# A change to a kernel

A Trainium2 kernel in raw Bass. Each change is traced through the code before it is run; then its result is given, and at the end why.

## The inputs

From the reference program:

~~~python
D_MODEL = 2048
BATCH = 1
SEQ = 256
DEPTH = 1
DEC_BATCH = 8
DEC_SEQ = 1
PAST_LEN = 2048
PAGE_SIZE = 128
D_MIX = D_MODEL
W_LRU = D_MIX // 2
W_SSD = D_MIX - W_LRU
LRU_HEADS = 16
LRU_BLOCK = W_LRU // LRU_HEADS
LRU_C = 8.0
SSD_HEAD_DIM = 64
SSD_HEADS = W_SSD // SSD_HEAD_DIM
SSD_GROUPS = 2
SSD_HPG = SSD_HEADS // SSD_GROUPS
SSD_STATE = 128
SSD_CHUNK = 128
CONV_W = 4
SSD_CONV_DIM = W_SSD + 2 * SSD_GROUPS * SSD_STATE
IN_COLS = 2 * W_LRU + W_SSD + SSD_CONV_DIM + SSD_HEADS
D_FF = 5632
N_MOD = 9
EPS = 1e-6
kernel_name = "hymba_style_rglru_ssd_macaron_decoder_step"
~~~

The reference program's inputs, by name, type and shape:

~~~text
x_prompt: float32 [1, 256, 2048]
x_sample: float32 [8, 1, 2048]
c_prompt: float32 [1, 2048]
c_sample: float32 [8, 2048]
state_lru_h: float32 [1, 8, 1024]
state_lru_conv: float32 [1, 8, 3, 1024]
state_ssm: float32 [1, 8, 16, 64, 128]
state_ssd_conv: float32 [1, 8, 3, 1536]
w_ada: float32 [1, 2048, 18432]
b_ada: float32 [1, 18432]
g_ffn1: float32 [1, 2048]
w_up1: float32 [1, 2048, 11264]
w_down1: float32 [1, 5632, 2048]
g_mix: float32 [1, 2048]
w_in: float32 [1, 2048, 4624]
lru_conv_w: float32 [1, 4, 1024]
lru_conv_b: float32 [1, 1024]
lru_wa: float32 [1, 16, 64, 64]
lru_ba: float32 [1, 1024]
lru_wi: float32 [1, 16, 64, 64]
lru_bi: float32 [1, 1024]
lru_lambda: float32 [1, 1024]
ssd_conv_w: float32 [1, 4, 1536]
ssd_conv_b: float32 [1, 1536]
ssd_dt_bias: float32 [1, 16]
ssd_A_log: float32 [1, 16]
ssd_D: float32 [1, 16]
ssd_norm_g: float32 [1, 1024]
w_out: float32 [1, 2048, 2048]
g_ffn2: float32 [1, 2048]
w_up2: float32 [1, 2048, 11264]
w_down2: float32 [1, 5632, 2048]
w_ada_f: float32 [2048, 4096]
b_ada_f: float32 [4096]
g_final: float32 [2048]
~~~

## The kernel

This version passes the check below. Parts that the changes do not touch are left out, as marked.

~~~python
from contextlib import ExitStack, contextmanager
import concourse.bass as bass
from concourse import mybir
F32 = mybir.dt.float32
F32R = mybir.dt.float32r
ALU = mybir.AluOpType
ACT = mybir.ActivationFunctionType
AX_X = mybir.AxisListType.X
P = 128
D = 2048
KD = D // P
NT = 256
NB = 8
COLS = NT + NB
FF = 5632
KF = FF // P
NCHUNK = 2
# ... lines 18 to 21 left out
KW = W // P
NHEAD = 16
# ... lines 24 to 32 left out
COUT = CPAD - (CW - 1)
SAMP0 = CW - 1 + NT
SH1, SC1, G1, SH2, SC2, G2, SH3, SC3, G3, SHF, SCF = range(11)
# ... lines 36 to 40 left out
S_Z = S_LRU + KW // 2
S_OUT = S_Z + KW // 4
S_FF2 = S_OUT + KD // 4
S_END = S_FF2 + NCHUNK * (UPS + DNS)
PIECES = {
# ... lines 46 to 61 left out
    at, copies, row = {}, [], 0
    for name, n in blocks:
        at[name] = row
# ... lines 65 to 72 left out
ROW_AT, ROW_COPIES, ROW_TILES, ROWS = packed(blocks_of_rows())
C_TILES = -(-(9 * KD) // P)
# ... lines 75 to 79 left out
N_ROWB = -(-(ROW_TILES - C_TILES) // 4)
OTHER_ROWS = 16 * (len([c for c in ROW_COPIES if c[2] >= C_TILES]) + 3)
OUT_AT, OUT_COPIES, OUT_TILES, OUT_ROWS = packed(OUT_BLOCKS)
class Chain:
    def __init__(self, eng, sem):
        self.eng, self.sem, self.n = eng, sem, 0
    def add(self, ins):
        ins.then_inc(self.sem, 1)
        self.n = self.n + 1
        return self.n
    def wait(self, n=None):
        self.eng.wait_ge(self.sem, self.n if n is None else n)
    def link(self, ins):
        self.add(ins)
        self.wait()
    @contextmanager
    def loop(self, lo, hi, links):
        base = self.n
# ... lines 98 to 101 left out
def build(nc, ins, outs):
    with ExitStack() as ctx:
        def sb(name, shape, dt=F32):
            return ctx.enter_context(nc.sbuf_tensor(name, shape, dt))
        def sem(name):
            return ctx.enter_context(nc.semaphore(name))
        x = sb("x", [P, KD, COLS])
        h_hi = sb("h_hi", [P, KD, COLS], F32R)
        h_lo = sb("h_lo", [P, KD, COLS], F32R)
        raw = sb("raw", [P, 4, 2 * PIECE])
        w_hi = sb("w_hi", [P, 4, PIECE], F32R)
        w_lo = sb("w_lo", [P, 4, PIECE], F32R)
        small = sb("small", [P, ROW_TILES * P])
        mods = sb("mods", [P, 11, KD, 9])
        gain = sb("gain", [P, KD, 9])
        gate = sb("gate", [P, KD, 9])
        ident = sb("ident", [P, P])
        tri = sb("tri", [P, P])
# ... lines 120 to 125 stand in the diff
        part2 = sb("part2", [P, 2, COLS])
        samp = sb("samp", [P, KD, NB])
        silu_g = sb("silu_g", [P, 2, COLS])
        ntile = sb("ntile", [P, 4, NT])
        heads_row = sb("heads_row", [1, 3 * NHEAD])
        heads = sb("heads", [P, 3, NHEAD])
        outcol = sb("outcol", [P, OUT_TILES * P])
        base = nc.sbuf_base
        base = -(-base // 64) * 64
        room = nc.sbuf_usable_end - base
        def layout(entries):
            at, made = base, []
            for name, shape, dt in entries:
                made.append(nc.alloc_sbuf_tensor_at(name, shape, dt, offset=at))
                size = 4
                for n in shape[1:]:
# ... lines 142 to 154 stand in the diff
            ("yrows", [P, 2, D], F32), ("ysrow", [P, P], F32)])
        (xbc, out_l, cin, cfull, cval, xdt, xdec, btok, cbm, s0, s0t, state, spread_b, spread_c,
         gates_w, th, rec, dA, spt, sp2, sp3, sp4, lam2, half_b, exp_a, cst, decl, tot, cdf, dfeat,
         dts_f, dcs_f, xsdt, zs) = layout([
            ("xbc", [P, KX, COLS], F32),
            ("out_l", [P, KW, COLS], F32),
            ("cin", [P, 2, 2, CPAD], F32), ("cfull", [P, 2, COUT], F32),
            ("cval", [P, 2, COLS], F32),
            ("xdt", [P, W], F32), ("xdec", [P, W], F32), ("btok", [P, 2, P], F32),
# ... lines 164 to 178 left out
        dtq = part2[:, 0, :]
        dexp = sumsq[0:NB, :, 0:P].rearrange("p a (b h) -> p a b h", h=NHEAD)
        outrow = xdt[:, 0:OUT_TILES * P].rearrange("p (a n) -> p a n", n=P)
        dmat = xdec[:, 0:4 * P].rearrange("p (r j n) -> p r j n", r=2, j=2)
        cexp = xdec[:, 4 * P:6 * P].rearrange("p (j n) -> p j n", j=2)
        main = ctx.enter_context(nc.psum_tensor("main", [P, 4, 512], F32))
        b4, b5, b6, b7 = (ctx.enter_context(nc.psum_tensor(f"b{n}", [P, 512], F32))
# ... lines 186 to 191 stand in the diff
        ada_used, ada_copied = sem("ada_used"), sem("ada_copied")
        ada_turned, mod_ready = sem("ada_turned"), sem("mod_ready")
        act_ready = sem("act_ready")
        consts_ready = sem("consts_ready")
        c_rows, x_rows, other_rows = sem("c_rows"), sem("x_rows"), sem("other_rows")
        rows_turned, rows_placed, c_ready = sem("rows_turned"), sem("rows_placed"), sem("c_ready")
        heads_spread, heads_ready = sem("heads_spread"), sem("heads_ready")
        sumsq_ready, sumsq_spread, std_ready = sem("sumsq_ready"), sem("sumsq_spread"), sem("std_ready")
        aff_ready, hhi_ready, h_ready = sem("aff_ready"), sem("hhi_ready"), sem("h_ready")
        act_chain, dve_chain, pool_chain = sem("act_chain"), sem("dve_chain"), sem("pool_chain")
        dt_turned, cs_spread, dt_exp, dA_ready = sem("dt_turned"), sem("cs_spread"), sem("dt_exp"), sem("dA_ready")
        abs_ready, decl_sub, decl_ready, dexp_ready = sem("abs_ready"), sem("decl_sub"), sem("decl_ready"), sem("dexp_ready")
        samp_spread, samp_placed = sem("samp_spread"), sem("samp_placed")
        mix_init, gates_zero, gates_in = sem("mix_init"), sem("gates_zero"), sem("gates_in")
        hist_ready, captured = sem("hist_ready"), sem("captured")
        conv0_ready, conv_ready, xbc_ready = sem("conv0_ready"), sem("conv_ready"), sem("xbc_ready")
        prep_turned, prep_done = sem("prep_turned"), sem("prep_done")
        st_made, st_placed = sem("st_made"), sem("st_placed")
        bc_made, d_ready, e_ready, cexp_raw, m_ready = (sem(n) for n in (
            "bc_made", "d_ready", "e_ready", "cexp_raw", "m_ready"))
        y_made, y_placed = sem("y_made"), sem("y_placed")
        gate_made, gate_taken, decay_tanh, decay_ready, sqrt_ready, hl_ready, out_l_ready, ix_ready = (
            sem(n) for n in ("gate_made", "gate_taken", "decay_tanh", "decay_ready", "sqrt_ready",
# ... lines 215 to 228 left out
        w_ada = ins["w_ada"][0].rearrange("(k p) n -> p k n", p=P)
# ... lines 230 to 232 left out
        def rows_of(name):
            a = ins[name]
            flat = {1: "a -> (a)", 2: "a b -> (a b)", 3: "a b c -> (a b c)",
                    4: "a b c d -> (a b c d)"}[len(a.shape)]
            return (a if len(a.shape) == 1 else a.rearrange(flat)).rearrange("(r p) -> r p", p=P)
        def smallcol(name, n, at=0):
            return small[:, ROW_AT[name] + at:ROW_AT[name] + at + n]
        g_of = {n: smallcol(n, KD) for n in ("g_ffn1", "g_mix", "g_ffn2", "g_final")}
        plan = []
# ... lines 242 to 256 left out
        s, e, o, vec = ffn_plan(0, 0, 0, 0, 2, (2, 2), (1, 1))
# ... lines 258 to 260 left out
        for what, n, first in (("xbc", S_LRU - S_XBC, S_XBC), ("lru", S_Z - S_LRU, S_LRU),
                               ("z", S_OUT - S_Z, S_Z), ("out", S_FF2 - S_OUT, S_OUT)):
            for t in range(n):
                plan.append((what, first + t, 1, 1, None, e, o, t))
                e, o = e + 1, o + 1
        s, e, o, vec = ffn_plan(1, S_FF2, e, o, vec, (1, 2), (0, 0))
        assert s == S_END and vec == 11
# ... lines 268 to 273 stand in the diff
            n = seg[2]
            lo, hi = int(peel_first), n - int(peel_last)
            for i in range(min(lo, n)):
# ... lines 277 to 279 left out
            elif hi > lo:
# ... lines 281 to 288 left out
        def at_step(seg, i, k):
            kind, s0_, _, per, _, e0, o0, _ = seg
# ... lines 291 to 298 left out
        def unit_source(seg, i, k, j):
            kind, _, _, per, _, _, _, what = seg
            if kind == "up":
                f, c, at = what
                col = i * (per * PAIR) + ((c * UPS + at + k) * PAIR + (0 if j < 2 else FF))
                return w_up[f][:, 8 * (j % 2):8 * (j % 2) + 8, bass.ds(col, PAIR)]
            if kind == "down":
                f, c, at = what
# ... lines 307 to 316 left out
        def raw_piece(m, kind):
            n, wide = PIECES[kind][m], WIDE[kind]
            first = PIECES[kind][m - 1] if m % 2 else 0
# ... lines 320 to 328 left out
        def cin_filled(idx):
            _, par, before = pair_of_conv(idx)
            return drained[par], before + 1
        def conv_params(idx, j):
            if idx < 6:
                t = 2 * idx + j
# ... lines 335 to 340 stand in the diff
        block = ctx.enter_context(nc.Block())
        @block.sync
        def _(sp):
            def ada_load(a, vec, k):
                if not isinstance(a, int) or a >= 2:
                    sp.wait_ge(ada_used, a - 1)
                if isinstance(vec, int) and vec >= SHF:
                    src = w_ada_f[:, k, (vec - SHF) * D:(vec - SHF + 1) * D]
                elif isinstance(vec, int):
                    src = w_ada[:, k, vec * D:(vec + 1) * D]
# ... lines 351 to 359 stand in the diff
                for i, _ in turns(sp, seg, peel_first=s_first == 0 or dynamic_f, peel_last=dynamic_f):
                    for k in range(per):
                        s = at_step(seg, i, k)[0]
                        for j in range(4):
                            if not isinstance(s, int) or s >= 1:
                                sp.wait_ge(lo_done, s * 8 + (2 * j - 6))
                            wide = WIDE[PIECE_KIND[kind]]
                            nk = sum(PIECES[PIECE_KIND[kind]][2 * j:2 * j + 2])
                            dst = raw[:, j, 0:nk * wide].rearrange("p (k n) -> p k n", n=wide)
                            sp.dma_start(dst, unit_source(seg, i, k, j)).then_inc(w_landed[j], 16)
                            if vec0 is not None:
                                vec = i + vec0
                                if j == 0 and k == 0 and what[0] == 1 and what[2] == 0:
                                    sp.wait_ge(h_ready, 3 * KD)
                                ada_load(vec * KD + 4 * k + j, vec, 4 * k + j)
            for q in range(4):
                sp.wait_ge(y_rows_even, q + 1)
                sp.wait_ge(y_rows_odd, q + 1)
                sp.dma_start(outs["y_prompt"][0].rearrange("(c p) n -> p c n", p=P)[:, :, q * 512:(q + 1) * 512],
                             yrows[:, :, q * 512:(q + 1) * 512]).then_inc(stored, 16)
            sp.wait_ge(y_rows_even, 5)
# ... lines 381 to 386 left out
        def _(pool):
# ... lines 388 to 395 left out
            pool.affine_select(out=tri[:, :], in_=ones[:, :], compare_op=ALU.is_ge, fill=0.0,
                               base=0, pattern=[[1, P]], channel_multiplier=-1).then_inc(consts_ready, 1)
# ... lines 398 to 442 left out
            def capture_h(q):
# ... lines 444 to 446 left out
                dst = outcol[:, OUT_AT["lru_h_sample"]:OUT_AT["lru_h_sample"] + NB * KW].rearrange(
# ... lines 448 to 460 left out
        def _(act):
            ch = Chain(act, act_chain)
            A = nc.scalar.activation
            def hi_piece(s, m, kind):
                v = s * 8 + m
                act.wait_ge(w_landed[m // 2], s * 16 + 16)
                if not isinstance(v, int) or v >= 4:
                    act.wait_ge(piece_used, v - 3)
                A(split_view(w_hi, m, kind), raw_piece(m, kind), ACT.Copy).then_inc(hi_done, 1)
            def pieces_ahead(s, j, kind, nxt):
                for m in (2 * j + 3, 2 * j + 4):
                    if m < 8:
                        hi_piece(s, m, kind)
                    elif nxt is not None:
                        hi_piece(s + 1, m - 8, nxt)
            def ada_copy(vec):
                act.wait_ge(ada_used, vec * KD + KD)
                A(ada_sum[:, :], b4[:, :], ACT.Copy).then_inc(ada_copied, 1)
# ... lines 479 to 507 stand in the diff
            def conv_first(idx):
                step, par, before = pair_of_conv(idx)
                r = idx % 2
                act.wait_ge(piece_used, 8 * step + (8 if par else 4))
# ... lines 512 to 517 left out
                A(windows(r)[:, :, :, CW - 1], main[:, 2 * par:2 * par + 2, NT:COLS], ACT.Copy).then_inc(drained[par], 1)
# ... lines 519 to 526 left out
            def xbc_silu(idx):
                act.wait_ge(conv_ready, 2 * (idx + 1))
                A(xbc[:, 2 * idx:2 * idx + 2, :], cval[:, :, :], ACT.Silu).then_inc(xbc_ready, 1)
# ... lines 530 to 556 left out
            def act_tasks(kind, t, j):
# ... lines 558 to 616 left out
                if (kind == "lru" and j == 0 and t) or (kind == "z" and u == 0):
                    q = t - 1 if kind == "lru" else 3
                    act.wait_ge(piece_used, 8 * (S_LRU + q) + 8)
                    if q:
                        act.wait_ge(out_l_ready, q)
                    A(gel[:, :, :], main[:, 2:4, 0:COLS], ACT.Gelu_apprx_tanh).then_inc(drained[1], 1)
                    act.wait_ge(decay_ready, q + 1)
                    A(th[:, 0, :, :], th[:, 0, :, :], ACT.Sqrt).then_inc(sqrt_ready, 1)
                if kind == "lru" and j < 2:
                    spread_copy(2 * t + j, (spread_b, spread_c)[j][:, :, :])
                if kind == "z" and j in (1, 3):
                    p_, par = 2 * t + j // 2, j // 2
                    act.wait_ge(piece_used, 8 * (S_Z + t) + (8 if par else 4))
                    act.wait_ge(out_l_ready, 4)
                    if p_:
# ... lines 632 to 646 stand in the diff
                        act.wait_ge(out_rows_ready, 1)
                        for name, r, tile, at, m in OUT_COPIES:
                            dst = outs[name].rearrange({3: "a b c -> (a b c)", 4: "a b c d -> (a b c d)"}[
                                len(outs[name].shape)]).rearrange("(r p) -> r p", p=P)
                            act.dma_start(dst[r:r + m, :], outrow[at:at + m, tile, :]).then_inc(stored, 16)
# ... lines 652 to 654 left out
                if kind == "out" and u == 15:
                    norm_std(4, D)
                    norm_hi(SH3, 2 * 17 + KW)
            up_done = 0
# ... lines 659 to 664 stand in the diff
                        follows = nxt if last and k == per - 1 else PIECE_KIND[kind]
                        for j in range(4):
                            pieces_ahead(s, j, PIECE_KIND[kind], follows)
                            if kind == "up" and j == 1:
                                act.wait_ge(piece_used, s * 8 + 4)
                                act.wait_ge(drained[1], o_)
                                A(silu_g[:, :, :], main[:, 0:2, 0:COLS], ACT.Silu).then_inc(drained[0], 1)
                            if kind not in ("up", "down"):
                                act_tasks(kind, what or 0, j)
                    if vec0 is not None:
                        ada_copy(i + vec0)
                if kind == "down" and what[0] == 0 and what[1] == 1 and plan[n + 1][0] == "dt":
# ... lines 677 to 683 stand in the diff
            act.wait_ge(y_turned, KW + 1)
            A(ysrow[:, :], b7[:, 0:P], ACT.Copy).then_inc(y_rows_even, 1)
        @block.vector
        def _(dve):
            ch = Chain(dve, dve_chain)
            TT, TS, STT = dve.tensor_tensor, dve.tensor_scalar, dve.scalar_tensor_tensor
            def lo_piece(s, m, kind):
                v = s * 8 + m
                dve.wait_ge(hi_done, v + 1)
                TT(split_view(w_lo, m, kind), raw_piece(m, kind),
                   split_view(w_hi, m, kind).bitcast(F32), ALU.subtract).then_inc(lo_done, 1)
# ... lines 695 to 700 left out
            def mod_place(vec):
                dve.wait_ge(ada_turned, vec + 1)
                src = b4[:, :].rearrange("p (q j r) -> p q j r", q=4, j=4)[:, :, :, 0:9]
                dst = mods[:, bass.ds(vec, 1), :, :].rearrange("p a (j q) r -> p (a q) j r", q=4)
                bias = small[:, bass.ds(vec * KD + ROW_AT["b_ada"], KD)].rearrange(
                    "p (j q) -> p q j", q=4).unsqueeze(3).to_broadcast([P, 4, 4, 9])
                for q in range(4):
                    ins_ = TT(dst[:, q, :, :], src[:, q, :, :], bias[:, q, :, :], ALU.add)
                ins_.then_inc(mod_ready, 1)
            def make_gain(vec, name):
                dve.wait_ge(mod_ready, vec + 1)
                ch.link(STT(gain[:, :, :], mods[:, vec, :, :], 1.0,
                            g_of[name].unsqueeze(2).to_broadcast([P, KD, 9]), ALU.add, ALU.mult))
# ... lines 714 to 730 stand in the diff
                    if k >= 4:
# ... lines 732 to 739 stand in the diff
                    if k in inserts:
                        lo_piece(0, inserts[k], "full")
                lo(KD - 2)
                lo(KD - 1)
            def add_branch(s, par, before, n0, squares):
                dve.wait_ge(piece_used, s)
                ps = main[:, 2 * par:2 * par + 2, :]
                ch.add(TT(part[:, :, 0:NT], ps[:, :, 0:NT],
# ... lines 748 to 751 left out
                xs = x[:, bass.ds(n0, 2), :]
                ch.link(TT(xs, xs, part[:, :, :], ALU.add))
                if squares:
                    ch.link(TT(part2[:, :, :], xs, xs, ALU.mult))
                    ch.link(TT(sumsq[:, :, :], sumsq[:, :, :], part2[:, :, :], ALU.add))
            def place(b):
                bank = (b5, b6)[b % 2]
# ... lines 759 to 769 stand in the diff
            dve.wait_ge(rows_placed, 1 + N_ROWB + KD // 2)
            ch.link(dve.tensor_copy(x[:, :, NT:COLS], smallcol("x_sample", NB * KD).rearrange("p (b k) -> p k b", k=KD)))
            dve.wait_ge(heads_spread, 1)
            ch.link(dve.tensor_copy(heads[:, :, :], b7[:, 0:3 * NHEAD].rearrange("p (a h) -> p a h", a=3)))
            ch.link(dve.memset(sumsq[:, :, :], 0.0))
            for k in range(0, KD, 2):
# ... lines 776 to 778 left out
                else:
                    TT(sumsq[:, :, :], sumsq[:, :, :], part2[:, :, :], ALU.add).then_inc(sumsq_ready, 1)
# ... lines 781 to 784 left out
            def conv_taps(idx):
# ... lines 786 to 791 left out
                for w in (1, 2):
                    for j in range(2):
# ... lines 794 to 796 left out
                        tap, _ = conv_params(idx, j)
                        mark = ch.add(STT(cfull[:, j, :], cin[:, r, j, w:w + COUT], tap(w),
# ... lines 799 to 801 left out
                for j in range(2):
                    tap, _ = conv_params(idx, j)
# ... lines 804 to 858 left out
            def dve_tasks(kind, t, j, s, o_, e_):
# ... lines 860 to 945 left out
                if (kind == "lru" and t) or kind == "z":
                    q = t - 1 if kind == "lru" else 3
                    if j == 1 and (kind == "lru" or t == 0):
# ... lines 949 to 959 left out
                        TT(out_l[:, 2 * q:2 * q + 2, :], gel[:, :, :], rec[:, :, :], ALU.mult).then_inc(out_l_ready, 1)
                if kind == "lru" and u or kind == "z" and u == 0:
                    sum_item(u - 1 if kind == "lru" else 15)
                if kind == "lru" and j == 3:
# ... lines 964 to 969 left out
                    TS(aa[:, :, :], rec[:, :, :], 2.0, -1.0, ALU.mult, ALU.add).then_inc(decay_ready, 1)
                    STT(th[:, 1, :, :], th[:, 1, :, :], 1.0, cval[:, :, :], ALU.add, ALU.mult).then_inc(ix_ready, 1)
                if kind == "z" and j in (1, 3):
# ... lines 973 to 977 left out
                    dve.wait_ge(y_placed, 8 + 2 * p_ + 2)
                    v = xbc[:, 2 * p_:2 * p_ + 2, 0:NT]
                    dve.tensor_copy(zs[:, 2 * p_:2 * p_ + 2, :], silu_g[:, :, NT:COLS])
                    TT(v, v, silu_g[:, :, 0:NT], ALU.mult).then_inc(sz_ready, 1)
                    dve.wait_ge(sz_ready, p_ + 1)
# ... lines 983 to 988 stand in the diff
                    ch.link(TT(ys, ys, samp[:, 0:KW, :], ALU.add))
                    ch.link(TT(ys, ys, zs[:, :, :], ALU.mult))
# ... lines 991 to 999 stand in the diff
                        if k < KW:
                            STT(xbc[:, k, :], xbc[:, k, :], smallcol("ssd_norm_g", 1, k), rstd[:, :],
                                ALU.mult, ALU.mult).then_inc(aff_ready, 1)
                        if k:
                            dve.wait_ge(hhi_ready, 2 * 17 + KW + k)
                            TT(h_lo[:, KW + k - 1, :], xbc[:, k - 1, :], h_hi[:, KW + k - 1, :].bitcast(F32),
                               ALU.subtract).then_inc(h_ready, 1)
# ... lines 1007 to 1015 left out
            for n, seg in enumerate(plan):
                kind, s_first, count, per, vec0, _, _, what = seg
# ... lines 1018 to 1030 left out
                for i, last in turns(dve, seg, peel_first=n == 0, peel_last=differs(n), chain=ch, links=links):
                    for k in range(per):
                        s, e_, o_, par = at_step(seg, i, k)
                        follows = nxt if last and k == per - 1 else PIECE_KIND[kind]
                        for j in range(4):
                            pieces_ahead(s, j, PIECE_KIND[kind], follows)
                            if kind == "up" and j == 3:
                                f, c, at = what
                                pair = i * per + (at + k)
                                done = i * per + (at + k + NCHUNK * UPS * f + UPS * c)
                                dve.wait_ge(piece_used, s * 8 + 8)
# ... lines 1042 to 1048 left out
                                TT(act_lo[:, bass.ds(pair * 2, 2), :], part[:, :, :], hi.bitcast(F32),
                                   ALU.subtract).then_inc(act_ready, 1)
# ... lines 1051 to 1053 left out
                            if kind not in ("up", "down"):
                                dve_tasks(kind, what or 0, j, s, o_, e_)
                    if vec0 is not None:
                        mod_place(i + vec0)
                if kind == "down" and squares and (n + 1 == len(plan) or plan[n + 1][0] != "down"):
                    dve.memset(part2[:, 0, 0:1], 0.0).then_inc(sumsq_ready, 1)
                    if what[0] == 0:
# ... lines 1061 to 1067 stand in the diff
                dve.wait_ge(y_turned, q + 1)
                dve.tensor_copy(yrows[:, :, q * PAIR:(q + 1) * PAIR],
                                main[:, q % 4, :].rearrange("p (c n) -> p c n", c=2)).then_inc(y_rows_odd, 1)
# ... lines 1071 to 1097 stand in the diff
                pe.wait_ge(ada_copied, vec + 1)
                for q in range(4):
                    last = turn(b4[:, q * P:(q + 1) * P], ada_sum[:, q * P:(q + 1) * P])
                last.then_inc(ada_turned, 1)
            def sumsq_total(n):
                pe.wait_ge(sumsq_ready, n)
                MM(b6[:, 0:COLS], ones[:, :], sumsq[:, 0, :], start=True, stop=False)
                MM(b6[:, 0:COLS], ones[:, :], sumsq[:, 1, :], start=False, stop=True).then_inc(sumsq_spread, 1)
            def piece(s, m, kind, par, h_base=None, act_base=None, before=None, in_act=False):
# ... lines 1107 to 1111 left out
                at = sum(group[:m % 4 if kind == "full" else m])
                total = sum(group)
                for kk in range(PIECES[kind][m]):
                    k = at + kk
                    if h_base is not None:
                        pe.wait_ge(h_ready, h_base + k + 1)
# ... lines 1118 to 1120 left out
                    for half in range(wide // P):
# ... lines 1122 to 1126 left out
                        last = MM(out, wl, hi[:, k, :], start=False, stop=k == total - 1)
                last.then_inc(piece_used, 1)
            def rows_batch(b):
                bank = (b5, b6)[b % 2]
                if b >= 2:
                    pe.wait_ge(rows_placed, b - 1)
                if b == 0:
                    pe.wait_ge(consts_ready, 1)
# ... lines 1135 to 1148 stand in the diff
                                        xrows[:, c, (k + kk) * P:(k + kk + 1) * P])
                last.then_inc(rows_turned, 1)
# ... lines 1151 to 1164 stand in the diff
                cs = slice(c * P, (c + 1) * P)
                if c == 0:
                    pe.wait_ge(xbc_ready, 6)
                    pe.wait_ge(samp_placed, 1)
                else:
                    pe.wait_ge(y_placed, 8)
# ... lines 1171 to 1174 left out
                for t in range(KW):
                    last = turn((b5, b6)[t // 4][:, (t % 4) * P:(t % 4 + 1) * P], xbc[:, t, cs])
                last.then_inc(prep_turned, 1)
            def states(c):
                pe.wait_ge(prep_done, c + 1)
                pe.wait_ge(st_placed, 2 + 2 * c)
                for t in range(KW):
                    last = MM((b5, b6)[t // 4][:, (t % 4) * P:(t % 4 + 1) * P], xdec[:, t * P:(t + 1) * P],
                              btok[:, t // 4, :], start=True, stop=True)
                last.then_inc(st_made, 1)
            def states_turned():
                pe.wait_ge(prep_done, 1)
                for g in range(2):
                    last = MM((b5, b6)[g][:, :], btok[:, g, :], xdec[:, g * 512:(g + 1) * 512], start=True, stop=True)
                last.then_inc(st_made, 1)
            def bcast(k):
# ... lines 1191 to 1199 left out
                for j in range(2):
                    h = 2 * t + j
                    last = MM(b5[:, j * P:(j + 1) * P], dA[:, c, h:h + 1].to_broadcast([P, P]), tri[:, :],
                              start=True, stop=True)
                last.then_inc(bc_made, 1)
            def y_item(k):
                c, t = k // 8, k % 8
                pe.wait_ge(m_ready, k + 1)
                if k:
# ... lines 1209 to 1218 stand in the diff
                if n:
                    pe.wait_ge(spread_done, n)
                if n % 2 == 0 and n:
                    pe.wait_ge(gate_taken, 2 * n)
                MM(b7[:, :], ones[:, :], diag.rearrange("p b n -> p (b n)"), start=True, stop=True).then_inc(diag_spread, 1)
            def gates(t):
# ... lines 1225 to 1234 left out
                MM(b4[:, 0:COLS], gates_w[:, 0, t, :], cval[:, t % 2, :], start=True, stop=True)
                MM(b7[:, 0:COLS], gates_w[:, 1, t, :], cval[:, t % 2, :], start=True, stop=True).then_inc(gate_made, 1)
            def pe_tasks(kind, t, j, e_):
                u = 4 * t + j
                if kind == "xbc":
                    if u == 0:
                        pe.wait_ge(drained[0], E_MIX_FIRST)
# ... lines 1242 to 1248 stand in the diff
                        MM(b7[:, 0:32], tri[:, :], both, start=True, stop=True)
                        MM(b7[:, 32:64], ones[:, :], both, start=True, stop=True).then_inc(cs_spread, 1)
                    if u == 6:
                        pe.wait_ge(dexp_ready, 1)
                        MM(b6[:, 0:2 * P].rearrange("p (a n) -> p a n", a=2), ones[0:NB, :],
                           sumsq[0:NB, :, 0:P], start=True, stop=True).then_inc(samp_spread, 1)
# ... lines 1255 to 1273 left out
                        bcast(r - 7)
                if kind == "lru":
                    if j < 2:
# ... lines 1277 to 1286 stand in the diff
                        bank = (b5, b6)[tile // 4]
                        if tile == 4:
                            pe.wait_ge(std_ready, 3)
                        last = turn(bank[:, (tile % 4) * P:(tile % 4 + 1) * P], outcol[:, tile * P:(tile + 1) * P])
                        if tile == 3 or tile == OUT_TILES - 1:
                            last.then_inc(out_turned, 1)
# ... lines 1293 to 1295 left out
            for n, seg in enumerate(plan):
                kind, s_first, count, per, vec0, _, _, what = seg
# ... lines 1298 to 1303 left out
                if kind == "out" and what == 0:
                    h_base = 2 * KD
                if kind == "down" and what[2] == 0:
                    act_base = NCHUNK * UPS * what[0] + UPS * what[1]
                for i, last in turns(pe, seg, peel_first=n == 0):
                    for k in range(per):
                        s, e_, o_, par = at_step(seg, i, k)
# ... lines 1311 to 1316 stand in the diff
                                else:
                                    par_m, first = par, m == 0
                                piece(s, m, pk, par_m, h_base if m < 4 or pk == "dt" else None,
                                      act_base, (e_, o_)[par_m] if first else None, kind == "down")
                            if kind not in ("up", "down"):
                                pe_tasks(kind, what or 0, j, e_)
                    if vec0 is not None:
                        ada_turn(i + vec0)
# ... lines 1325 to 1331 stand in the diff
                    for c in range(2):
                        last = turn(main[:, q % 4, c * NT + kk * P:c * NT + (kk + 1) * P],
                                    ntile[:, (2 * q + kk) % 4, c * P:(c + 1) * P])
                last.then_inc(y_turned, 1)
            turn(b7[:, 0:P], part[:, 0, 0:P]).then_inc(y_turned, 1)
_INS = ["x_prompt", "x_sample", "c_prompt", "c_sample", "state_lru_h", "state_lru_conv", "state_ssm",
        "state_ssd_conv", "w_ada", "b_ada", "g_ffn1", "w_up1", "w_down1", "g_mix", "w_in", "lru_conv_w",
# ... lines 1339 to 1346 left out
def kernel(**inputs):
# ... lines 1348 to 1352 left out
    arrays, ins, outs = {}, {}, {}
    for name in _INS:
        a = _np.ascontiguousarray(inputs[name])
        arrays[f"in_{name}"] = a
        ins[name] = nc.dram_tensor(f"in_{name}", a.shape, _mybir.dt.from_np(a.dtype), kind="ExternalInput").ap()
    for name, shape in _OUTS:
        outs[name] = nc.dram_tensor(f"out_{name}", shape, _mybir.dt.float32, kind="ExternalOutput").ap()
# ... lines 1360 to 1362 left out
~~~

## The check

Each version is built for the chip and then run in the instruction-level simulator with its race detector on. The run must end, and the outputs must be finite and agree with the reference within bounds. A version can fail by a data race, a semaphore race, a deadlock, NaN or inf, wrong values, a read of memory that it has not written, or a refusal by the build. The simulator fills memory that was never written with NaN and refuses most reads of bytes that still belong to an earlier tile.

## Change 1, to the kernel above

~~~diff
--- before.py
+++ after.py
@@ -120,6 +120,7 @@
         ones = sb("ones", [P, P])
         cT = sb("cT", [P, KD, 32])
         eps = sb("eps", [P, 1])
+        warm = sb("warm", [P, 4])
         rstd = sb("rstd", [P, COLS])
         sumsq = sb("sumsq", [P, 2, COLS])
         part = sb("part", [P, 2, COLS])
@@ -142,13 +143,12 @@
                     size *= n
                 at += -(-size // 32) * 32
             assert at <= base + room, (entries[0][0], at - base, room)
-            print(entries[0][0], "free", base + room - at)
             return made
         ada, ada_sum, act_hi, act_lo = layout([
             ("ada", [P, 2, D], F32), ("ada_sum", [P, 512], F32),
             ("act_hi", [P, KC, COLS], F32R), ("act_lo", [P, KC, COLS], F32R)])
-        _, _, rowbuf, xrows = layout([
-            ("ada_s", [P, 2, D], F32), ("ada_sum_s", [P, 512], F32),
+        _, _, ada_more, rowbuf, xrows = layout([
+            ("ada_s", [P, 2, D], F32), ("ada_sum_s", [P, 512], F32), ("ada_more", [P, 2, D], F32),
             ("rowbuf", [P, ROW_TILES, P], F32), ("xrows", [P, 2, D], F32)])
         _, _, yrows, ysrow = layout([
             ("ada_e", [P, 2, D], F32), ("ada_sum_e", [P, 512], F32),
@@ -186,6 +186,7 @@
                           for n in range(4, 8))
         w_landed = [sem(f"w_landed{j}") for j in range(4)]
         ada_landed = [sem(f"ada_landed{j}") for j in range(2)]
+        first_landed = [sem(f"first_landed{j}") for j in range(4)]
         hi_done, lo_done = sem("hi_done"), sem("lo_done")
         piece_used = sem("piece_used")
         drained = [sem("drained_even"), sem("drained_odd")]
@@ -268,6 +269,7 @@
         E_MIX_FIRST = [g[5] for g in plan if g[0] == "xbc"][0]
         DRAIN_GL = [g[6] for g in plan if g[0] == "lru"][0]
         AFF_FINAL = 2 * (KD + 1) + KW + (KD + 1) + 1
+        HHI_FINAL = 2 * (KD + 1) + 2 * KW + (KD + 1)
         PIECE_KIND = {"up": "full", "down": "down", "dt": "dt", "xbc": "full", "lru": "full",
                       "z": "full", "out": "full"}
         def turns(eng, seg, peel_first=False, peel_last=False, chain=None, links=0):
@@ -335,6 +337,10 @@
                 return (lambda w: smallcol("ssd_conv_w", 1, w * KX + t)), smallcol("ssd_conv_b", 1, t)
             t = 2 * (idx - 6) + j
             return (lambda w: smallcol("lru_conv_w", 1, w * KW + t)), smallcol("lru_conv_b", 1, t)
+        def row_copies(eng, of_c, landed):
+            for name, r, tile, at, m in ROW_COPIES:
+                if (tile < C_TILES) == of_c:
+                    eng.dma_start(rowbuf[at:at + m, tile, :], rows_of(name)[r:r + m, :]).then_inc(landed, 16)
         def item_place(n):
             q, i = n // 4, n % 4
             return 4 * (q // 2) + i, slice(4 * (q % 2), 4 * (q % 2) + 4)
@@ -351,9 +357,12 @@
                 else:
                     src = w_ada[:, k, bass.ds(vec * D, D)]
                 sp.dma_start(ada[:, k % 2, :], src).then_inc(ada_landed[k % 2], 16)
-            for vec in (SH1, SC1):
-                for k in range(KD):
-                    ada_load(vec * KD + k, vec, k)
+            row_copies(sp, True, c_rows)
+            for a in range(2 * KD):
+                if a >= 4:
+                    sp.wait_ge(ada_used, a - 3)
+                dst = (ada, ada_more)[(a // 2) % 2][:, a % 2, :]
+                sp.dma_start(dst, w_ada[:, a % KD, bass.ds(a // KD * D, D)]).then_inc(first_landed[a % 4], 16)
             for n, seg in enumerate(plan):
                 kind, s_first, _, per, vec0, _, _, what = seg
                 dynamic_f = vec0 is not None and vec0 >= SHF
@@ -479,29 +488,27 @@
             def norm_std(n, width):
                 act.wait_ge(sumsq_spread, n)
                 A(rstd[:, :], b6[:, 0:COLS], ACT.Sqrt, bias=eps[:, 0:1], scale=1.0 / width).then_inc(std_ready, 1)
+            def load_sqrt(n):
+                A(warm[:, n:n + 1], eps[:, 0:1], ACT.Sqrt)
             def norm_hi(shift, a0, inserts=()):
-                act.wait_ge(aff_ready, a0 + 1)
-                A(h_hi[:, :, NT:COLS], samp[:, :, :], ACT.Copy).then_inc(hhi_ready, 1)
                 for k in range(KD):
-                    act.wait_ge(aff_ready, a0 + 2 + k)
+                    act.wait_ge(aff_ready, a0 + 1 + (k > 0) + k)
+                    if k == 1:
+                        A(h_hi[:, :, NT:COLS], samp[:, :, :], ACT.Copy).then_inc(hhi_ready, 1)
                     A(h_hi[:, k, 0:NT], ntile[:, k % 4, :], ACT.Identity,
                       bias=mods[:, shift, k, 0:1]).then_inc(hhi_ready, 1)
                     if k in inserts:
                         hi_piece(0, inserts[k], "full")
-            def row_copies(names, s):
-                for name, r, tile, at, m in ROW_COPIES:
-                    if (tile < C_TILES) == names:
-                        act.dma_start(rowbuf[at:at + m, tile, :], rows_of(name)[r:r + m, :]).then_inc(s, 16)
-            row_copies(True, c_rows)
             for c in range(2):
                 act.dma_start(xrows[:, c, :], ins["x_prompt"][0, c * P:(c + 1) * P, :]).then_inc(x_rows, 16)
-            row_copies(False, other_rows)
-            for n, name in enumerate(("ssd_dt_bias", "ssd_A_log", "ssd_D")):
-                act.dma_start(heads_row[0:1, n * NHEAD:(n + 1) * NHEAD], ins[name]).then_inc(other_rows, 16)
             act.wait_ge(rows_placed, 1)
             act.wait_ge(consts_ready, 1)
             A(cT[:, :, 0:9], small[:, 0:9 * KD].rearrange("p (r k) -> p k r", k=KD), ACT.Silu).then_inc(c_ready, 1)
+            row_copies(act, False, other_rows)
+            for n, name in enumerate(("ssd_dt_bias", "ssd_A_log", "ssd_D")):
+                act.dma_start(heads_row[0:1, n * NHEAD:(n + 1) * NHEAD], ins[name]).then_inc(other_rows, 16)
             ada_copy(SH1)
+            load_sqrt(0)
             ada_copy(SC1)
             norm_std(1, D)
             norm_hi(SH1, 0, {3: 0, 7: 1, 11: 2})
@@ -632,15 +639,18 @@
                         act.wait_ge(sz_ready, p_)
                     A(silu_g[:, :, :], main[:, 2 * par:2 * par + 2, 0:COLS], ACT.Silu).then_inc(drained[par], 1)
                 if kind == "z" and u == 7:
-                    act.wait_ge(piece_used, 8 * S_OUT)
+                    act.wait_ge(piece_used, 8 * S_OUT - 2)
                     for k in range(KW):
                         A(h_hi[:, k, :], out_l[:, k, :], ACT.Copy).then_inc(hhi_ready, 1)
                     norm_std(3, W)
+                    act.wait_ge(piece_used, 8 * S_OUT)
                     for k in range(KW):
                         act.wait_ge(aff_ready, 2 * 17 + k + 1)
                         A(h_hi[:, KW + k, :], xbc[:, k, :], ACT.Copy).then_inc(hhi_ready, 1)
                 if kind == "out":
-                    if u == 1:
+                    if u == 3:
+                        load_sqrt(3)
+                    if u == 2:
                         act.wait_ge(out_turned, 2)
                         A(outrow[:, 0:4, :], b5[:, :].rearrange("p (a n) -> p a n", n=P), ACT.Copy)
                         A(outrow[:, 4, :], b6[:, 0:P], ACT.Copy).then_inc(out_rows_ready, 1)
@@ -659,6 +669,8 @@
             for n, seg in enumerate(plan):
                 kind, s_first, count, per, vec0, _, _, what = seg
                 nxt = last_kind(n)
+                if kind == "down" and what[1] == NCHUNK - 1 and plan[n - 1][0] == "up":
+                    load_sqrt(1 + what[0])
                 for i, last in turns(act, seg, peel_first=n == 0, peel_last=differs(n)):
                     for k in range(per):
                         s, e_, o_, par = at_step(seg, i, k)
@@ -677,7 +689,15 @@
                     norm_std(2, D)
                     norm_hi(SH2, 17)
             norm_std(5, D)
-            for q in range(0, KW, 2):
+            for q in range(KW + 2):
+                for k in (2 * q, 2 * q + 1):
+                    if k < KD:
+                        act.wait_ge(aff_ready, AFF_FINAL + k + 1)
+                        A(ntile[:, k % 4, :], ntile[:, k % 4, :], ACT.Identity,
+                          bias=mods[:, SHF, k, 0:1]).then_inc(hhi_ready, 1)
+                q -= 2
+                if q < 0 or q % 2:
+                    continue
                 act.wait_ge(y_turned, q + 1)
                 A(yrows[:, :, q * PAIR:(q + 1) * PAIR],
                   main[:, q % 4, :].rearrange("p (c n) -> p c n", c=2), ACT.Copy).then_inc(y_rows_even, 1)
@@ -714,17 +734,15 @@
             def make_gate(vec, factor):
                 dve.wait_ge(mod_ready, vec + 1)
                 ch.link(TS(gate[:, :, :], mods[:, vec, :, :], factor, None, ALU.mult))
-            def norm_samples(n, shift):
-                dve.wait_ge(std_ready, n)
-                ch.link(dve.reciprocal(rstd[:, :], rstd[:, :]))
+            def norm_samples():
                 ch.link(TT(samp[:, :, :], x[:, :, NT:COLS],
                            rstd[:, NT:COLS].unsqueeze(1).to_broadcast([P, KD, NB]), ALU.mult))
                 ch.link(TT(samp[:, :, :], samp[:, :, :], gain[:, :, 1:9], ALU.mult))
             def norm(n, shift, a0, h0, inserts=()):
-                norm_samples(n, shift)
-                TT(samp[:, :, :], samp[:, :, :], mods[:, shift, :, 1:9], ALU.add).then_inc(aff_ready, 1)
+                dve.wait_ge(std_ready, n)
+                ch.link(dve.reciprocal(rstd[:, :], rstd[:, :]))
                 def lo(k):
-                    dve.wait_ge(hhi_ready, a0 + 2 + k)
+                    dve.wait_ge(hhi_ready, a0 + 1 + (k > 0) + k)
                     STT(h_lo[:, k, 0:NT], ntile[:, k % 4, :], mods[:, shift, k, 0:1],
                         h_hi[:, k, 0:NT].bitcast(F32), ALU.add, ALU.subtract).then_inc(h_ready, 1)
                 for k in range(KD):
@@ -732,8 +750,11 @@
                         dve.wait_ge(h_ready, h0 + k - 3)
                     STT(ntile[:, k % 4, :], x[:, k, 0:NT], gain[:, k, 0:1], rstd[:, 0:NT],
                         ALU.mult, ALU.mult).then_inc(aff_ready, 1)
+                    if k == 0:
+                        norm_samples()
+                        TT(samp[:, :, :], samp[:, :, :], mods[:, shift, :, 1:9], ALU.add).then_inc(aff_ready, 1)
                     if k == 1:
-                        dve.wait_ge(hhi_ready, a0 + 1)
+                        dve.wait_ge(hhi_ready, a0 + 2)
                         TT(h_lo[:, :, NT:COLS], samp[:, :, :], h_hi[:, :, NT:COLS].bitcast(F32), ALU.subtract)
                     if k >= 2:
                         lo(k - 2)
@@ -759,11 +780,12 @@
                 dve.wait_ge(rows_turned, b + 1)
                 if b == 0:
                     dve.tensor_copy(small[:, 0:C_TILES * P], bank[:, 0:C_TILES * P]).then_inc(rows_placed, 1)
-                elif b <= N_ROWB:
+                elif b > KD // 2:
+                    b -= KD // 2
                     lo_r, hi_r = (C_TILES + 4 * (b - 1)) * P, min((C_TILES + 4 * b) * P, ROWS)
                     dve.tensor_copy(small[:, lo_r:hi_r], bank[:, 0:hi_r - lo_r]).then_inc(rows_placed, 1)
                 else:
-                    k = 2 * (b - 1 - N_ROWB)
+                    k = 2 * (b - 1)
                     dve.tensor_copy(x[:, k:k + 2, 0:NT], bank[:, :].rearrange("p (k n) -> p k n", k=2)).then_inc(rows_placed, 1)
             for b in range(1 + N_ROWB + KD // 2):
                 place(b)
@@ -983,6 +1005,9 @@
                     ch.link(TT(part2[:, :, 0:NT], v, v, ALU.mult))
                     ch.link(TT(sumsq[:, :, 0:NT], sumsq[:, :, 0:NT], part2[:, :, 0:NT], ALU.add))
                 if kind == "z" and u == 7:
+                    for k in range(KW):
+                        dve.wait_ge(hhi_ready, 2 * 17 + k + 1)
+                        TT(h_lo[:, k, :], out_l[:, k, :], h_hi[:, k, :].bitcast(F32), ALU.subtract).then_inc(h_ready, 1)
                     dve.wait_ge(st_sum, 16)
                     ys = xbc[:, 0:KW, NT:COLS]
                     ch.link(TT(ys, ys, dfeat[:, :].unsqueeze(2).to_broadcast([P, KW, NB]), ALU.mult))
@@ -991,9 +1016,6 @@
                     ch.link(TT(samp[:, 0:KW, :], ys, ys, ALU.mult))
                     dve.tensor_reduce(sumsq[:, 0, NT:COLS], samp[:, 0:KW, :].rearrange("p t b -> p b t"),
                                       AX_X, ALU.add).then_inc(sumsq_ready, 1)
-                    for k in range(KW):
-                        dve.wait_ge(hhi_ready, 2 * 17 + k + 1)
-                        TT(h_lo[:, k, :], out_l[:, k, :], h_hi[:, k, :].bitcast(F32), ALU.subtract).then_inc(h_ready, 1)
                     dve.wait_ge(std_ready, 3)
                     ch.link(dve.reciprocal(rstd[:, :], rstd[:, :]))
                     for k in range(KW + 1):
@@ -1061,7 +1083,9 @@
                         make_gain(SC2, "g_mix")
                         norm(2, SH2, 17, KD)
             make_gain(SCF, "g_final")
-            norm_samples(5, SHF)
+            dve.wait_ge(std_ready, 5)
+            ch.link(dve.reciprocal(rstd[:, :], rstd[:, :]))
+            norm_samples()
             ysamp = part[:, 0, 0:P].rearrange("p (b k) -> p k b", k=KD)
             TT(ysamp, samp[:, :, :], mods[:, SHF, :, 1:9], ALU.add).then_inc(aff_ready, 1)
             def y_odd(q):
@@ -1071,27 +1095,32 @@
             for k in range(KD):
                 if k >= 4:
                     dve.wait_ge(y_turned, (k - 4) // 2 + 1)
-                mark = ch.add(TT(ntile[:, k % 4, :], x[:, k, 0:NT], rstd[:, 0:NT], ALU.mult))
+                STT(ntile[:, k % 4, :], x[:, k, 0:NT], gain[:, k, 0:1], rstd[:, 0:NT],
+                    ALU.mult, ALU.mult).then_inc(aff_ready, 1)
                 if k % 4 == 2 and k >= 6:
                     y_odd(k // 2 - 2)
-                ch.wait(mark)
-                TS(ntile[:, k % 4, :], ntile[:, k % 4, :], gain[:, k, 0:1], mods[:, SHF, k, 0:1],
-                   ALU.mult, ALU.add).then_inc(aff_ready, 1)
             y_odd(7)
         @block.tensor
         def _(pe):
             MM = nc.tensor.matmul
-            def turn(out, src, rows=P):
+            def turn(out, src):
+                return nc.tensor.transpose(out, src, ident[:, :])
+            def turn_part(out, src, rows=P):
                 return MM(out, src, ident[0:rows, 0:rows], start=True, stop=True)
-            def ada_product(vec, k):
-                pe.wait_ge(ada_landed[k % 2], vec * (8 * 16) + 16 * (k // 2 + 1))
+            def ada_product(vec, k, first=False):
+                if first:
+                    src = (ada, ada_more)[(k // 2) % 2]
+                    pe.wait_ge(first_landed[k % 4], 16 * (vec * 4 + k // 4 + 1))
+                else:
+                    src = ada
+                    pe.wait_ge(ada_landed[k % 2], (vec - 2) * (8 * 16) + 16 * (k // 2 + 1))
                 if k == 0:
                     if isinstance(vec, int) and vec == 0:
                         pe.wait_ge(c_ready, 1)
                     else:
                         pe.wait_ge(mod_ready, vec)
                 for j in range(4):
-                    last = MM(b4[32 * j:32 * j + 32, :], cT[:, k, :], ada[:, k % 2, j * 512:(j + 1) * 512],
+                    last = MM(b4[32 * j:32 * j + 32, :], cT[:, k, :], src[:, k % 2, j * 512:(j + 1) * 512],
                               start=k == 0, stop=k == KD - 1, tile_position=(0, 32 * j))
                 last.then_inc(ada_used, 1)
             def ada_turn(vec):
@@ -1135,14 +1164,16 @@
                     pe.wait_ge(c_rows, 16 * len([c for c in ROW_COPIES if c[2] < C_TILES]))
                     for tile in range(C_TILES):
                         last = turn(bank[:, tile * P:(tile + 1) * P], rowbuf[:, tile, :])
-                elif b <= N_ROWB:
+                elif b > KD // 2:
+                    b -= KD // 2
                     pe.wait_ge(other_rows, OTHER_ROWS)
                     for n, tile in enumerate(range(C_TILES + 4 * (b - 1), min(C_TILES + 4 * b, ROW_TILES))):
                         rows = min(P, ROWS - tile * P)
-                        last = turn(bank[:, n * P:n * P + rows], rowbuf[0:rows, tile, :], rows)
+                        last = (turn if rows == P else turn_part)(
+                            bank[:, n * P:n * P + rows], rowbuf[0:rows, tile, :], *([rows] if rows < P else []))
                 else:
                     pe.wait_ge(x_rows, 32)
-                    k = 2 * (b - 1 - N_ROWB)
+                    k = 2 * (b - 1)
                     for kk in range(2):
                         for c in range(2):
                             last = turn(bank[:, kk * NT + c * P:kk * NT + (c + 1) * P],
@@ -1151,14 +1182,14 @@
             rows_batch(0)
             batches = 1 + N_ROWB + KD // 2
             for k in range(KD):
-                ada_product(SH1, k)
+                ada_product(SH1, k, first=True)
                 if 2 <= k < 2 + batches - 1:
                     rows_batch(k - 1)
                 if k == 2 + batches - 1:
                     MM(b7[:, 0:3 * NHEAD], ones[0:1, :], heads_row[0:1, :], start=True, stop=True).then_inc(heads_spread, 1)
             ada_turn(SH1)
             for k in range(KD):
-                ada_product(SC1, k)
+                ada_product(SC1, k, first=True)
             sumsq_total(1)
             ada_turn(SC1)
             def prep(c):
@@ -1209,10 +1240,12 @@
                     pe.wait_ge(y_placed, k)
                 for j in range(2):
                     h = 2 * t + j
-                    out = b6[64 * j:64 * j + 64, 0:P]
-                    last = MM(out, xdt[:, 64 * h:64 * h + 64], dmat[:, k % 2, j, :], start=True, stop=c == 0)
-                    if c:
-                        last = MM(out, s0t[:, 64 * h:64 * h + 64], cexp[:, j, :], start=False, stop=True)
+                    last = MM(b6[64 * j:64 * j + 64, 0:P], xdt[:, 64 * h:64 * h + 64], dmat[:, k % 2, j, :],
+                              start=True, stop=c == 0)
+                for j in range(2 * c):
+                    h = 2 * t + j
+                    last = MM(b6[64 * j:64 * j + 64, 0:P], s0t[:, 64 * h:64 * h + 64], cexp[:, j, :],
+                              start=False, stop=True)
                 last.then_inc(y_made, 1)
             def diag_sum(n):
                 pe.wait_ge(diag_ready, n + 1)
@@ -1242,7 +1275,7 @@
                         pe.wait_ge(std_ready, 2)
                         turn(b6[:, 0:P], dtq[:, 0:P])
                         turn(b6[:, P:2 * P], dtq[:, P:2 * P])
-                        turn(b6[0:NB, 2 * P:3 * P], dtq[:, 2 * P:2 * P + NB], P).then_inc(dt_turned, 1)
+                        turn_part(b6[0:NB, 2 * P:3 * P], dtq[:, 2 * P:2 * P + NB]).then_inc(dt_turned, 1)
                     if u == 3:
                         pe.wait_ge(dA_ready, 1)
                         both = dA[:, 0:2, :].rearrange("p c h -> p (c h)")
@@ -1277,10 +1310,7 @@
                         diag_sum(2 * t + j)
                     else:
                         gates(2 * t + j - 2)
-                if kind == "z" and u == 7:
-                    pe.wait_ge(y_placed, 16)
-                    sumsq_total(3)
-                if kind == "out" and u == 0:
+                if kind == "out" and u == 1:
                     pe.wait_ge(captured, 10)
                     pe.wait_ge(h_captured, 4)
                     for tile in range(OUT_TILES):
@@ -1311,6 +1341,9 @@
                         for j in range(4):
                             if vec0 is not None:
                                 ada_product(i + vec0, 4 * k + j)
+                            if kind == "out" and what == 0 and j == 1:
+                                pe.wait_ge(y_placed, 16)
+                                sumsq_total(3)
                             for m in (2 * j, 2 * j + 1):
                                 if pk == "full":
                                     par_m, first = m // 4, m % 4 == 0
@@ -1325,7 +1358,7 @@
                 if kind == "down" and what[1] == NCHUNK - 1 and (n + 1 == len(plan) or plan[n + 1][0] != "down"):
                     sumsq_total(2 if what[0] == 0 else 5)
             for q in range(KW):
-                pe.wait_ge(aff_ready, AFF_FINAL + 2 * q + 2)
+                pe.wait_ge(hhi_ready, HHI_FINAL + 2 * q + 2)
                 if q >= 4:
                     pe.wait_ge((y_rows_even, y_rows_odd)[q % 2], (q - 4) // 2 + 1)
                 for kk in range(2):
~~~

### Trace

1. Inventory, in diff order.
- `warm` [P,4] is added.
- The layout print goes, and `ada_more` enters the second overlay.
- `first_landed[0..3]` and `HHI_FINAL` are new; `row_copies` becomes shared.
- SP issues the c rows and a four-slot first ada load.
- ACT gets `load_sqrt`, a reordered `norm_hi`, and later other-row loads.
- ACT z u==7 waits are split, and the `outrow` copy moves from u==1 to u==2.
- ACT's final loop adds the shift to `ntile` in place.
- DVE `norm` does tile 0 before the samples. `place` takes x batches before row batches. The `h_lo` half moves earlier, and the final pass is one STT.
- PE `turn` becomes a transpose and `turn_part` keeps the matmul. `ada_product` gets `first`, `y_item` is split, `sumsq_total(3)` and the output turns move, and the last loop waits on `hhi_ready`.

2. Space. KC is not printed; as FF/P/NCHUNK it would be 22. The first overlay is then 16384+2048+2·(22·264·4)=64896 bytes. The second is 3·16384+2048+512·ROW_TILES, which stays below that for up to 26 tiles. The exact ROW_TILES is left out. The k loop must place all batches by k=15, so 1+N_ROWB+8 is at most 15, which puts ROW_TILES near or below 26. The `warm` tensor itself is 16 bytes a partition.

3. First ada loads. Slot a%4 is `(ada, ada_more)[(a//2)%2][:, a%2]`. For a=4 the wait `ada_used, a - 3` is 1, meaning product 0 is done; for a=31 it is 28, meaning product 27, the same slot. PE reads the same slot, since KD=16 is a multiple of 4. It waits `16 * (vec * 4 + k // 4 + 1)`: 16 at vec 0 k=0, 128 at vec 1 k=15. Does any semaphore have two DMAs in flight? The next load on a slot follows the product that waited for the last one, so none does.

4. Hand-over to the two-slot scheme. Load a=32 waits `ada_used` 31. Its target `ada[:,0]` was last read by product 28. `ada_landed` now starts at zero, and PE waits `(vec - 2) * 128 + 16`; `ffn_plan(0, 0, 0, 0, 2, ...)` starts vec at 2. The counts agree.

5. Startup cycle? SP's c rows lead to PE `rows_batch(0)`, then DVE `place(0)`, then ACT `cT`, then `c_ready`, then product 0, then SP a=4. ACT issues the other rows after `cT`, and PE first needs them at b=9, in k=10. Batches 1..8 give k=2*(b-1)=0..14. Bank and `rows_turned`/`rows_placed` waits use b before `b -= KD // 2` on both engines. `heads_row` is counted in OTHER_ROWS and read after those batches. No cycle appears.

6. Overlay reuse. `ada_more`, `rowbuf` and `xrows` alias the act buffers. The act writes come after `dve.wait_ge(piece_used, s * 8 + 8)`, and PE reads the staged bytes earlier in its own order. The Trainium skill says matmuls complete in program order.

7. `norm`/`norm_hi` counts. DVE posts tile 0 as a0+1, samples as a0+2, tile k≥1 as a0+2+k. ACT waits a0+1 at k=0 and a0+3 at k=1, which covers samples, then a0+17 at k=15. ACT posts a0+1, samples a0+2, k=1 a0+3. Could DVE's `hhi_ready, a0 + 2` at k=1 block ACT? The k=1 STT that gives a0+3 is issued before that wait. `lo(0)` wants a0+1, `lo(15)` a0+17. The total stays 17.

8. `turn` as transpose. Printed calls are 128×128 fp32 with F32 PSUM output; short ones (`rows < P`, the NB-column dt case) use `turn_part`. The Trainium skill says a transpose writes the input dtype, so F32 to F32 is legal. Calls inside omitted lines cannot be inspected. No open accumulation is visible in a bank that a turn writes: b4 is turned only after `ada_copied`.

9. `y_item`. The two halves go to partitions 0–63 and 64–127. With c=0 `range(0)` adds nothing; with c=1 each half gets one non-start addition. The skill makes a start clear written bits per bank × quadrant, so the second start does not clear the first half.

10. z u==7. ACT writes `h_hi[:, 0:8]` after piece_used 8·S_OUT−2. Do the last two z pieces still read them? `unit_source` gives rows 8..15 to j=3, i.e. m=6,7, so they read k≥8. ACT's silu at j=3 has in any case waited for 8·(S_Z+1)+8. DVE `h_lo` follows `hhi_ready`, and PE's `h_ready` counts keep their order.

11. Moved `sumsq_total(3)`. At out what 0, PE first runs m=0,1, k 0..7, whose `h_lo` does not need std; the first three pieces were prepared in z j=3. It then waits `sumsq_ready` 3, which DVE posts before `std_ready, 3`. ACT's `norm_std(3)` waits only for `sumsq_spread`, then both fill k 8..15 for m=2,3. Piece 3 comes at j=0 of out, once z u==7 has finished. No loop closes.

12. Output turns. PE issues them at u==1 after m=3; tile 4 waits `std_ready, 3`, so b6 has been read. ACT at u==2 first makes pieces 7 and 8; piece 8 needs piece 4 used, whose inputs were made at j=0. PE reaches it after the turns, independent of ACT's copy. Later b6 writes follow pieces that ACT issues after the copy.

13. `load_sqrt`. `warm` columns 0, 1, 2, 3 are written once each and never read. `eps` is read after ACT's `consts_ready`; its writer is left out. Indices stay within 4.

14. Final. AFF_FINAL=34+8+17+1=60; HHI_FINAL=34+16+17=67, matching posts. ACT shifts k=0,1 to reach 69, PE q=0 waits 69. DVE k=4 waits y_turned 1 before reusing slot 0. PE q=4 waits even 1, posted by ACT iteration 2 after k=4,5; k=8,9 come in iteration 4. PE q=5 needs `y_odd(1)` at k=6, q=7 needs `y_odd(3)` at k=10. ACT's last evacuation, q=6, is in iteration 8. All eight turns proceed. `ysamp` precedes tile 0's aff, which ACT waited for, so the last turn of `part` is ordered.

15. Weighing. No fault was followed to a failure. The riskiest access is the early `h_hi[:, 0:8]` overwrite in z, closed by `act.wait_ge(piece_used, 8 * S_OUT - 2)` and the row split. Remaining doubt lies in omitted lines, chiefly other `turn` callers. The forecast is that the version passes.

Verdict before the run: it passes the check (chance of passing: 85 in 100).

### Result

The version passed the check.

## Why change 1 passed

A near version deadlocked:

~~~text
DeadlockException: Deadlock detected!
simulate(): machine quiescent with 20 timeline(s) still parked — deadlock:
  core 0 I-1027: parked on SemWait { wait: SyncWait { sync_type: semaphore, id: 111, ant_name: Some("lo_done"), wait_mode: sem_ge_imm, wait_value: Some(388), wait_reg: None }, receive_overhead_ns: 0 }
  core 0 I-15894: parked on SemWait { wait: SyncWait { sync_type: semaphore, id: 131, ant_name: Some("std_ready"), wait_mode: sem_ge_imm, wait_value: Some(3), wait_reg: None }, receive_overhead_ns: 29 }
[cut]
~~~

From that version to this one:

~~~diff
--- before.py
+++ after.py
@@ -651,5 +651,5 @@
                     if u == 3:
                         load_sqrt(3)
-                    if u == 1:
+                    if u == 2:
                         act.wait_ge(out_turned, 2)
                         A(outrow[:, 0:4, :], b5[:, :].rearrange("p (a n) -> p a n", n=P), ACT.Copy)
@@ -1311,5 +1311,5 @@
                     else:
                         gates(2 * t + j - 2)
-                if kind == "out" and u == 0:
+                if kind == "out" and u == 1:
                     pe.wait_ge(captured, 10)
                     pe.wait_ge(h_captured, 4)
~~~

The tightest place is the start of the `out` segment on PE. `sumsq_total(3)` now runs when `what == 0 and j == 1`, ahead of pieces 2 and 3. The output turns contain `if tile == 4: pe.wait_ge(std_ready, 3)`, and `std_ready` reaches 3 only after ACT's `norm_std(3, W)` sees `sumsq_spread` at 3, which that PE sum posts.

In this version the turns sit under `if kind == "out" and u == 1`, at the end of j=1, so PE issues the sum first. In the near version `u == 0` put them at the end of j=0. PE would wait at tile 4 for a value that depended on a matmul later in its own stream.

The message shows I-15894 parked on `std_ready` 3. It names no engine, and DVE has the same wait, so PE is the likely, not the certain, owner. `lo_done` 388 equals 49·8+2·1−6, an SP weight-load wait, likely downstream.

ACT's matching move from `u == 1` to `u == 2` lets it issue piece 8 before it waits `out_turned`. Whether that move alone was needed is not run. The deciding rule, that a wait must not precede its producer's cause on one in-order stream, comes from the code.

On a chip. No chip run of this version is shown, and a pass in the simulator leaves that open.

The trace in hindsight. Steps 11 and 12 decided it: the sum before m=2,3 and the turns "at u==1 after m=3". They never set out the PE, ACT, PE cycle that an earlier turn would close, and step 15 named a different risk, the `h_hi` overwrite.

Step 11 is false in "the first three pieces were prepared in z j=3". `pieces_ahead` makes `2 * j + 3` and `2 * j + 4`, so j=3 gives the next step's pieces 1 and 2; piece 0 is made at j=2. The conclusion stands.

Steps 2, 8 and 13 rested partly on left-out lines: ROW_TILES, other `turn` callers and the writer of `eps`. The pass settles these for the build and the simulator only.

To carry over. When a reduction is moved later in one engine's stream, check every wait on that same stream that depends, through another engine, on its result, and confirm that each now comes after the moved instruction.
